# A change to a kernel

A Trainium2 kernel in Tile. Each change is traced through the code before it is run; then its result is given, and at the end why.

## The inputs

From the reference program:

~~~python
D_MODEL = 1024
BATCH = 1
SEQ = 1024
DEPTH = 1
CHUNK = 64
RET_HEADS = 4
RET_QK_DIM = 256
RET_V_DIM = 256
RET_QK = RET_HEADS * RET_QK_DIM
RET_V = RET_HEADS * RET_V_DIM
POOL_WINDOWS = (2, 4, 8, 16)
POOL_GROUPS = 4
POOL_GROUP_DIM = 256
POOL_WIDTH = POOL_GROUPS * POOL_GROUP_DIM
N_BRANCH = 2
IN_WIDTH = 2 * RET_QK + 2 * RET_V + POOL_WIDTH + N_BRANCH * D_MODEL
D_FF = 2816
ROPE_BASE = 10000.0
NORM_EPS = 1e-6
FFN_RES_WEIGHT = 0.5
kernel_name = "hybrid_retention_pool_macaron"
_drawn_inputs = setup_inputs
def setup_inputs(seed: int = 0) -> dict:
    key = jax.random.key(seed)
    ks = jax.random.split(key, 20)
    f32 = jnp.float32
    def nrm(k, shape, fan_in):
        return jax.random.normal(k, shape, f32) * (fan_in ** -0.5)
    def gain(k, shape):
        return 1.0 + 0.02 * jax.random.normal(k, shape, f32)
    return {
        "x": jax.random.normal(ks[0], (BATCH, SEQ, D_MODEL), f32),
        "norm_ffn1": gain(ks[1], (DEPTH, D_MODEL)),
        "ffn1_w_in": nrm(ks[2], (DEPTH, D_MODEL, 2 * D_FF), D_MODEL),
        "ffn1_w_out": nrm(ks[3], (DEPTH, D_FF, D_MODEL), D_FF),
        "norm_mix": gain(ks[4], (DEPTH, D_MODEL)),
        "w_in": nrm(ks[5], (DEPTH, D_MODEL, IN_WIDTH), D_MODEL),
        "gate_bias": 0.02 * jax.random.normal(ks[6], (DEPTH, N_BRANCH, D_MODEL), f32),
        "pool_w": nrm(ks[7], (DEPTH, POOL_GROUPS, POOL_GROUP_DIM, POOL_GROUP_DIM), POOL_GROUP_DIM),
        "pool_scale": gain(ks[8], (DEPTH, POOL_WIDTH)),
        "w_ret_up": nrm(ks[9], (DEPTH, RET_V, D_MODEL), RET_V),
        "w_pool_up": nrm(ks[10], (DEPTH, POOL_WIDTH, D_MODEL), POOL_WIDTH),
        "w_out": nrm(ks[11], (DEPTH, D_MODEL, D_MODEL), D_MODEL),
        "norm_ffn2": gain(ks[12], (DEPTH, D_MODEL)),
        "ffn2_w_in": nrm(ks[13], (DEPTH, D_MODEL, 2 * D_FF), D_MODEL),
        "ffn2_w_out": nrm(ks[14], (DEPTH, D_FF, D_MODEL), D_FF),
        "norm_final": gain(ks[15], (D_MODEL,)),
    }
def setup_inputs(seed=0):
    import zlib
    import numpy as np
    out = dict(_drawn_inputs(seed))
    spreads = {}
    factors = {'norm_ffn1': 5.562,
     'norm_mix': 3.919,
     'gate_bias': 8.0,
     'pool_scale': 20.9,
     'norm_ffn2': 21.38,
     'norm_final': 8.187}
    for name, (base, spread) in spreads.items():
        noise = np.random.default_rng([zlib.crc32(name.encode()), seed]).standard_normal(out[name].shape)
        drawn = base * np.exp(spread * noise) if base else spread * noise
        out[name] = __import__('jax').numpy.asarray(drawn.astype(out[name].dtype))
    for name, factor in factors.items():
        out[name] = (out[name] * factor).astype(out[name].dtype)
    return out
~~~

## The kernel

This version passes the check below. Parts that the changes do not touch are left out, as marked.

~~~python
from collections import deque
from contextlib import ExitStack, nullcontext
from itertools import chain
import numpy as np
import concourse.bass as bass
from concourse import mybir
from concourse._compat import with_exitstack
F32 = mybir.dt.float32
F32R = mybir.dt.float32r
BF16 = mybir.dt.bfloat16
AF = mybir.ActivationFunctionType
ALU = mybir.AluOpType
ADD, SUB, MUL = ALU.add, ALU.subtract, ALU.mult
P = 128
S = 1024
D = 1024
KT = D // P
H = S // 2
# ... lines 19 to 22 left out
HD = 256
CHUNK = 64
EPS = 1e-6
V_FFN1, V_MIX, V_FFN2, V_FINAL, V_SCALE, V_B0, V_B1, V_ONE = (i * KT for i in range(8))
NV = 8 * KT
C_ID, C_ONE, C_CNT, C_VDEC, C_DSQ, C_DEC = 0, P, 2 * P, 2 * P + 64, 2 * P + 96, 2 * P + 128
NC = 2 * P + 160
N_PS, N_SUM = 6, 2
N_MV, N_T4, N_RAW, N_WT, N_TL, N_C2 = 28, 9, 5, 3, 3, 6
# ... lines 32 to 35 left out
ORDER = [(o[0], int(o[1])) for o in
         "q0 k0 q1 t0 p0 t1 p1 t2 p2 t3 p3 t4 k1 t5 q2 t6 k2 t7 q3 g0 k3 g1 g2 g3".split()]
class Flow:
    def __init__(self):
        self.back, self.rate = deque(), 2
# ... lines 41 to 55 left out
    def until(self, ready):
        while not ready():
            self.back.popleft()()
    def add(self, *work):
        self.back.extend(work)
@with_exitstack
def block_kernel(ctx: ExitStack, tc, x, x_tok, vecs, f1_in, f1_out, w_in, w_v, pool_w, w_ret, w_pool, w_o,
# ... lines 63 to 65 left out
    tt = nc.vector.tensor_tensor
    stt = nc.vector.scalar_tensor_tensor
    act = nc.scalar.activation
    copy = nc.scalar.copy
    soon = tc.high_priority
    flow = Flow()
    cp = ctx.enter_context(tc.tile_pool(name="cp", bufs=1))
    sb = ctx.enter_context(tc.tile_pool(name="sb", bufs=1))
    ps = ctx.enter_context(tc.tile_pool(name="ps", bufs=N_PS, space=bass.MemoryType.PSUM))
    dr = ctx.enter_context(tc.tile_pool(name="dr", bufs=1, space=bass.MemoryType.DRAM))
    def mv(name):
        return sb.tile([P, 2, H], F32R, tag="mv", bufs=N_MV, name=name)
    def tl2(name):
        return sb.tile([P, 2, H], F32R, tag="tl", bufs=N_TL, name=name)
    def wt(name):
        return sb.tile([P, 2, 8, P], F32R, tag="wt", bufs=N_WT, name=name)
    def raw(name):
        return sb.tile([P, S], F32, tag="raw", bufs=N_RAW, name=name)
    def tl(name):
        return sb.tile([P, S], F32, tag="tl", bufs=N_TL, name=name)
    def t4(name):
        return sb.tile([P, S], F32, tag="t4", bufs=N_T4, name=name)
    def c2(name):
        return sb.tile([P, H], F32, tag="c2", bufs=N_C2, name=name)
    def bank(name):
        return ps.tile([P, H], F32, tag="ps", name=name)
    def sum_bank(name):
        return ps.tile([P, H], F32, tag="sum", bufs=N_SUM, name=name)
# ... lines 94 to 97 left out
    def half(t, j):
        return t[:, j * H : (j + 1) * H]
    def flat(w, j, n, at=0):
        return w[:, j, at : at + n].rearrange("p a b -> p (a b)")
    def split(hi, lo, src):
        copy(hi, src)
        tt(lo, src, hi.bitcast(F32), SUB)
    def split_scaled(hi, lo, src, by):
        act(hi, src, AF.Copy, scale=by)
# ... lines 107 to 111 left out
    def weights(src, name):
        w = wt(name)
        n = src.shape[-1] // P
        split(flat(w, 0, n), flat(w, 1, n), src)
        return w
    def mm3(dst, w, m, start, stop):
        mm(dst, w[0], m[0], start=start, stop=False, skip_group_check=True)
        mm(dst, w[0], m[1], start=False, stop=False, skip_group_check=True)
        mm(dst, w[1], m[0], start=False, stop=stop, skip_group_check=True)
    def parts(m, at=slice(None)):
        return m[:, 0, at], m[:, 1, at]
# ... lines 123 to 139 left out
    def inverse_root(sums, n, name, by=None):
        m = sums.shape[-1]
        def st(k):
            return sb.tile([P, 8], F32, tag="st", bufs=10, name=f"{name}{k}")[:, :m]
# ... lines 144 to 154 left out
        r = sb.tile([P, 8], F32, tag="rt", bufs=3, name=f"{name}r")[:, :m]
        tt(r, r1, t, MUL)
        if by is not None:
            tt(r, r, by[1], MUL)
        return r
    def token_sums(ssq, tiles, name):
        sums = bank(f"{name}sum")
        for k, j in enumerate(tiles):
# ... lines 163 to 165 left out
    def spread(r, name):
        n = r.shape[-1]
        b = bank(f"{name}b")[:, : n * P]
        dg = c2(f"{name}dg")[:, : n * P]
# ... lines 170 to 173 left out
    def spread_by_dma(r, name, dst):
        n = r.shape[-1]
        b = bank(f"{name}turned")[:n, :P]
        nc.tensor.transpose(b, r, ident)
        rows = c2(f"{name}rows")[:n, :P]
        copy(rows, b)
        line = dr.tile([n, P], F32, tag=f"{name}line", name=f"{name}line")
        load(line, rows)
        load(dst, line.rearrange("j p -> (j p)").unsqueeze(0).to_broadcast([P, n * P]))
    class Norm:
        def __init__(self, name):
            self.name, self.ssq, self.seen = name, None, set()
        def square(self, mt, tokens, src):
            if self.ssq is None:
                self.ssq = t4(f"{self.name}ssq")
            dst = self.ssq[:, tokens]
            if tokens.start not in self.seen:
                act(dst, src, AF.Square)
                self.seen.update(range(tokens.start, tokens.stop, HD))
            else:
                q = c2(f"{self.name}q{mt}_{tokens.start}")[:, : tokens.stop - tokens.start]
# ... lines 195 to 206 stand in the diff
                load(self.keep[mt][:, tokens], src)
            self.square(mt, tokens, src)
        def put(self, n, i, src, by=None):
            m = mv(f"{self.name}{n}{i}")
            if by is None:
                split(m[:, 0], m[:, 1], src)
            else:
                split_scaled(m[:, 0], m[:, 1], src, by)
            self.M[n, i] = m
        def g(self, mt, v=None):
            v = vec if v is None else v
            return v[:, self.gain + mt : self.gain + mt + 1]
# ... lines 219 to 222 left out
        def r22(self, i):
            R22 = self.tiles[i + 4, 1]
            act(R22, R22, AF.Copy, scale=self.g(i + 4))
        def t2(self, i):
            R11, R12, R22 = self.tiles[i, 0], self.tiles[i, 1], self.tiles[i + 4, 1]
            t1 = self.t1s[i] = c2(f"{self.name}t1{i}")
            tt(t1, R12, R11, SUB)
            stt(R11, t1, self.g(i, neg), R22, MUL, ADD)
            self.put("T2", i, R11)
        def t1(self, i):
            self.put("T1", i, self.t1s.pop(i), self.g(i))
        def t3(self, i):
            R12, R22 = self.tiles[i, 1], self.tiles[i + 4, 1]
            stt(R12, R12, self.g(i, neg), R22, MUL, ADD)
            self.put("T3", i, R12)
        def r21(self, i):
# ... lines 239 to 279 stand in the diff
            self.put("T4", i, R21)
        def work(self, *steps):
            for f in steps:
                for i in range(4):
                    flow.add(lambda f=f, i=i: f(i))
        def stats(self, sums=None):
            def go():
                r = inverse_root(sums if sums is not None else token_sums(self.ssq, range(8), self.name), D, self.name)
                self.r_tok = r
                rb = t4(f"{self.name}rb")
                spread_by_dma(r, self.name, rb)
                self.rb = rb
            flow.add(go)
        def operand(self, n, i):
            flow.until(lambda: (n, i) in self.M)
            return self.M[n, i]
        def rms(self):
            flow.until(lambda: self.rb is not None)
            return self.rb
    def none():
        pass
    def strassen(nx, src, outs, order, inner=False, ready=None):
        t, G = {}, [{} for _ in outs]
        width = len(outs) * H
        tag = outs[0][0]
        def fresh(n):
            return raw(f"{tag}{n}")[:, :width]
        def blocks():
            needs = {0: ("L11",), 1: ("L21", "L22"), 2: ("L21", "L22"), 3: ("L21", "L22"), 4: ("L12",), 5: ("L12",), 6: ("L22",)}
            for name in dict.fromkeys(name for n in order for name in needs[n]):
                t[name] = fresh(name)
                load(t[name], src[("L11", "L21", "L22", "L12").index(name)])
        def sums():
            if "S1" in t:
                return
            t["S1"] = fresh("S1")
            tt(t["S1"], t["L21"], t["L22"], ADD)
            t["S3"] = t.pop("L21")
            tt(t["S3"], t["L11"], t["S3"], SUB)
        def s2():
            if "S2" not in t:
# ... lines 321 to 326 stand in the diff
        def prep(n, make=None):
            def go():
                if ready is not None:
                    if n in ready:
                        two = [sb.tile([P, S], F32R, tag="raw", bufs=N_RAW, name=f"{tag}w{n}{j}") for j in range(2)]
                        t["w", n] = two
                        for j in range(2):
# ... lines 334 to 338 left out
                if make:
                    make()
                if n == "S2":
                    s2()
                t["w", n] = weights(t[n], f"{tag}w{n}")
            return go
        def prod(z, dst, w, m, start, stop):
            for i in range(4):
                k = 4 * z + i
# ... lines 348 to 355 stand in the diff
            g["a"] = bank(f"{name}a")
            prod(z, "a", "L11", "R11", True, False)
            g["b"] = sum_bank(f"{name}b")
            with soon():
                copy(g["b"], g["a"])
# ... lines 361 to 367 stand in the diff
                    outs[z][1]((1, 1), G[z]["b"], G[z]["p7"])
        def b5(z):
            prod(z, "b", "S1", "T1", False, False)
            G[z]["b5"] = True
            fourth(z)
        def b7(z):
# ... lines 374 to 385 stand in the diff
            ended(z)
        def b3(z):
            prod(z, "b", "S4", "R22", False, True)
            second(z)
        def b4(z):
            prod(z, "e", "L22", "T4", False, True)
            with soon():
                outs[z][1]((1, 0), G[z]["e"], G[z]["v"])
            ended(z)
        def ended(z):
            G[z]["ends"] = G[z].get("ends", 0) + 1
# ... lines 397 to 441 stand in the diff
            if ready is not None:
                return prep("L11")()
            blocks()
# ... lines 445 to 451 stand in the diff
        for k, p in enumerate(made):
            order = first if k == 0 else final if p is made[-1] else middle
            by = p(order, 0 < nx.within <= k)
# ... lines 455 to 464 stand in the diff
    def plain(M, nk, src, name, evac):
        t = {}
        for q in range(0, nk, 4):
            def prep(q=q):
                if q == 0:
                    r = raw(f"{name}raw")
                    load(r[:, : nk * P], src)
                    t["w"] = weights(r[:, : nk * P], f"{name}w")
            def body(q=q):
                if q == 0:
                    t["dst"] = [bank(f"{name}d{j}") for j in range(2)]
                for i in range(4):
                    w = parts(t["w"], q + i)
                    m = [parts(M(q + i)[j]) for j in range(2)]
                    first, final = q + i == 0, q + i == nk - 1
                    for j in range(2):
                        mm(t["dst"][j], w[0], m[j][0], start=first, stop=False)
                        mm(t["dst"][j], w[0], m[j][1], start=False, stop=False)
                    for j in range(2):
                        mm(t["dst"][j], w[1], m[j][0], start=False, stop=final)
                if q + 4 == nk:
                    evac(t["dst"])
# ... lines 487 to 501 stand in the diff
                    tt(dst, in0, half(nx.rb, j), MUL)
                    return
                else:
                    copy(dst, in0)
                if tile == 0:
                    flow.add(lambda: tt(dst, dst, half(nx.rms(), j), MUL))
            def end():
                gate, up = gate_up
                def swish():
                    act(gate, gate, AF.Silu)
                flow.add(lambda: tt(up, up, nx.rms(), MUL), swish, lambda: tt(up, gate, up, MUL))
                hid[g] = up
# ... lines 514 to 523 stand in the diff
                def w2():
                    tt(R12, R22, half(e["n"], 0), SUB)
                    load(R[k], lo)
                    load(T[k], hi)
                def w3():
# ... lines 529 to 536 stand in the diff
            return lambda *how: strassen(nx, [w[row, n, :, at] for n in range(4)], [group(g) for g in groups], *how)
        if not start:
            return in_turn(nx, (made(k, gs) for k, gs in enumerate(SWIGLU)))
        (g, other), *rest = SWIGLU_FIRST
# ... lines 541 to 547 stand in the diff
                if j == 0:
                    if i == 0:
                        w[o] = wt(f"{name}w{o}")
                    split(flat(w[o], 0, 4, 4 * i), flat(w[o], 1, 4, 4 * i), blocks[2 * o + i])
            def body():
                if i == 0:
                    t[o] = bank(f"{name}{o}{j}")
                for k in range(4):
                    mm3(t[o], parts(w[o], 4 * i + k), parts(nx.operand(("R11", "R12", "R21", "R22")[2 * i + j], k)),
                        i == 0 and k == 0, i == 1 and k == 3)
                if i == 1:
                    evac((o, j), t[o], None)
                    if (o, j) == (1, 1):
                        end()
            return prep, body
        return [step(o, i, j) for j in range(2) for i in range(2) for o in range(2)]
    ops_done = {}
    def ffn_out(ops, ready, w, res, name, sink, end, final=None, beside=iter(())):
        R, T, B, T4 = ops
# ... lines 567 to 581 left out
        def kept(store, k):
            store[k] = sb.tile([P, S], F32, tag="mv", bufs=N_MV, name=f"{name}s{len(store)}_{k}")[:, : wide(k)]
            return store[k]
        W = {}
        def weights_of(n, k, make):
# ... lines 587 to 596 left out
        def w2(k):
            L12 = block(3, k)
            tt(S2[k], L12, S2[k], SUB)
            return L12
        def p1(k):
# ... lines 602 to 610 left out
        def p6(k):
# ... lines 612 to 617 left out
        def p2(k):
# ... lines 619 to 622 left out
        def p7(k):
            return weights_of("p7", k, lambda: S3[k]), half(t["r"], 1)
        def p5(k):
            return weights_of("p5", k, lambda: S1[k]), both("T1", k, lambda z: B[z][:, :H])
        def p3(k):
            return weights_of("p3", k, lambda: S2[k]), both("R22", k, lambda z: T[z][:, H:])
        def p4(k):
            return weights_of("p4", k, lambda: block(2, k)), both("T4", k, lambda z: T4[z])
        bk = {}
        def step(n, f, k, where, start, after):
            o = {}
            def prep():
                o["w"], X = f(k)
                o["m"] = operand(X, f"{name}{n}m{k}")
            def body():
                if start and k == 0:
                    for i in range(4):
                        bk[where, i] = (sum_bank if where == "b" and i < N_SUM else bank)(f"{name}{n}{where}{i}")
                for i in range(4):
                    mm3(bk[where, i], parts(o["w"][0], o["w"][1] + i), parts(o["m"]), start and k == 0, k == FH - 1)
                    if k == FH - 1:
                        after(i)
                if (n, k) in BESIDE:
                    flow.add(*(f for _, f in zip(range(1), beside)))
            return prep, body
        def at(mt, tokens):
# ... lines 649 to 664 left out
        def onto(mt, j, where, i, last=True):
# ... lines 666 to 700 left out
        flow.rate = 1
# ... lines 702 to 704 left out
        flow.rate = 2
# ... lines 706 to 717 left out
        def near(k):
            def prep():
                l = both("L22", k, lambda z: w[2, z])
                r = both("T4", k, lambda z: T4[z])
                L[k], X[k] = (operand(v, f"{name}p4{n}{k}") for v, n in ((l, "w"), (r, "m")))
            def body():
                flow.rate = 1
                for i in range(4):
                    mm3(bk["b", i][:, :HD], parts(L[k], slice(i * P, (i + 1) * P)), parts(X[k], slice(0, HD)), False,
                        k == FH - 1)
                    if k == FH - 1:
                        q = at(i + 4, slice(0, HD))
                        with soon():
                            stt(q, bk["b", i][:, :HD], 0.5, q, MUL, ADD)
                        flow.add(lambda i=i, q=q: sink(i + 4, slice(0, HD), q))
                        if i == 3:
                            end(1, acc)
                if k in turns:
                    mt, z = turns[k]
                    final.turn(mt, z, [at(mt + i, slice(HD + z * P, HD + (z + 1) * P)) for i in range(4)])
            return prep, body
        turns = {2: (0, 0), 3: (0, 1), 5: (4, 0), 6: (4, 1)}
        banks = {}
        def far(z, ks):
            def body():
                flow.rate = 4
                if z not in banks:
                    banks[z] = sum_bank(f"{name}far{z}")
                for k in ks:
                    x = parts(X[k], slice(HD + z * P, HD + (z + 1) * P))
                    for n, (i, j) in enumerate(((0, 0), (0, 1), (1, 0))):
                        mm(banks[z], x[i], L[k][:, j], start=k == 0 and n == 0, stop=k == FH - 1 and n == 2,
                           skip_group_check=True)
                if k == FH - 1:
                    final.rows(z, banks[z])
            return none, body
        for k in range(FH):
            yield near(k)
# ... lines 756 to 762 stand in the diff
    def quarters(j, mts):
        for mt in mts:
            first.tiles[mt, j] = half(xt[mt], j)
            load(first.tiles[mt, j], x[mt, :, j * H : (j + 1) * H])
    load(lead[0], f1_in[0, 0, :, :H])
    quarters(0, range(4))
    load(lead[2], f1_in[0, 1, :, :H])
    load(lead[1], f1_in[0, 3, :, :H])
# ... lines 771 to 775 left out
    first.work(first.r11, first.r21, first.r12, first.r22, first.p22, first.t2, first.t1, first.t3, first.t4_)
    x_sums = sb.tile([P, 8], F32, tag="ss", bufs=2, name="x_sums")
# ... lines 778 to 781 left out
    for t in range(8):
        flow.add(lambda t=t: x_square(t))
    first.stats(x_sums)
    ops1 = spill("r", FH), spill("t", FH), spill("b", FH), spill("m", FH, H)
    h1, h2 = spill("h1", KT), spill("h2", KT)
# ... lines 787 to 789 left out
    def ffn1():
        for n, step in enumerate(ffn_in(first, f1_in, ops1, "a", lead)):
            flow.rate = 1 if n < 40 else 2
            yield step
        yield from ffn_out(ops1, ops_done["a"], f1_out, x, "b", mix.quarter, end1,
                           beside=forms_of_o)
    mix = Next("n2", V_MIX, h1)
    def end_of(nx):
        def end(part, acc):
            if part == 0:
                nx.work(nx.r11, nx.r22, nx.t2, nx.t1, nx.t3, nx.p22)
# ... lines 801 to 813 left out
    def project(kind, n):
# ... lines 815 to 817 left out
        def evac(which, in0, in1):
            if not pair:
                pair.extend((t4(f"{name}A"), t4(f"{name}B")))
            tile, j = which
            dst = half(pair[tile], j)
            if in1 is None:
                if scaled:
                    tt(dst, in0, half(mix.rms(), j), MUL)
                else:
                    copy(dst, in0)
                return
            tt(dst, in0, in1, ADD)
            if scaled:
                tt(dst, dst, half(mix.rms(), j), MUL)
# ... lines 832 to 848 left out
        def keep(dst):
# ... lines 850 to 857 left out
        def gate(i):
# ... lines 859 to 863 left out
        def window(i):
            win = 2 << n
# ... lines 866 to 882 left out
        def end():
# ... lines 884 to 891 left out
    def values(order, inner):
        L11, L21, L22, L12 = range(4)
        raws, w, b, U = {}, {}, {}, {}
# ... lines 895 to 898 left out
        def p1(h):
            raws["a", h] = block(L11, h)
            return raws["a", h]
        def p2(h):
            return block(L12, h)
        def p6(h):
# ... lines 905 to 909 left out
        def p5(h):
            return raws.pop(("S1", h))
        def p3(h):
# ... lines 913 to 917 left out
        def p7(h):
# ... lines 919 to 921 left out
        def p4(h):
# ... lines 923 to 936 left out
        def keep(o, j, key, t):
# ... lines 938 to 951 left out
        def onto(dst, where, src, *out):
            def go(t):
                tt(of(dst, t), b[where][t], of(src, t), ADD)
                if out:
                    flow.add(lambda: keep(*out, dst, t))
            return go
        def product(name, form, where, start, after):
            def prep(h):
                w[name, h] = weights(name(h), f"vw{len(w)}")
            def body(h):
                if start and h == 0:
                    b[where] = [bank(f"v{where}{t}") for t in range(4)]
                for t in range(4):
                    for k in range(2):
                        x = parts(mix.operand(form, 2 * h + k), slice(t * P, (t + 1) * P))
                        wk = [flat(w[name, h], j, 4, 4 * k) for j in range(2)]
                        dst = b[where][t]
                        mm(dst, x[0], wk[0], start=start and h == 0 and k == 0, stop=False, skip_group_check=True)
                        mm(dst, x[0], wk[1], start=False, stop=False, skip_group_check=True)
                        mm(dst, x[1], wk[0], start=False, stop=h == 1 and k == 1, skip_group_check=True)
                    if h == 1:
                        with soon():
                            after(t)
# ... lines 975 to 986 left out
        made = [pair(n) for n in range(len(ORDER) // 2)]
# ... lines 988 to 993 left out
        flow.rate = 2
    M = {}
    def pool(n):
        Mg, w = {}, []
        def prep():
            await_stored(f"p{n}")
            for i in range(2):
                r = t4(f"pl{n}{i}")
                load(r, pooled[2 * n + i])
                Mg[i] = [operand(half(r, j), f"pl{n}{i}{j}") for j in range(2)]
            r = c2(f"pw{n}")
            load(r, pool_w[n])
            w.append(weights(r, f"pw{n}"))
        def body():
            for i in range(2):
                mt = 2 * n + i
                dst = [bank(f"px{mt}{j}") for j in range(2)]
                for kt in range(2):
                    for j in range(2):
                        mm3(dst[j], parts(w[0], 2 * kt + i), parts(Mg[kt][j]), kt == 0, kt == 1)
                M[mt] = []
                for j in range(2):
                    m = mv(f"po{mt}{j}")
                    with soon():
                        split_scaled(m[:, 0], m[:, 1], dst[j], vec[:, V_SCALE + mt : V_SCALE + mt + 1])
                    M[mt].append(m)
# ... lines 1020 to 1022 left out
            def evac(dst, mt=mt):
                gt = raw(f"pg{mt}")
                await_stored(f"t{(KT + mt) // 2}")
                load(gt, gates[KT + mt])
                for j in range(2):
                    tt(half(gt, j), dst[j], half(gt, j), MUL)
                load(pm[mt], gt)
            yield from plain(M.get, KT, w_pool[mt], f"pu{mt}", evac)
    def fillers():
        for n, (prep, body) in enumerate(pools):
# ... lines 1033 to 1039 left out
    class Unit:
        def __init__(self, h, nh):
            self.h, self.nh, self.name = h, nh, f"{h}{nh}"
            self.st = None
# ... lines 1044 to 1054 left out
                self.dec = sb.tile([P, H], F32, tag="dec", bufs=1, name=f"dec{self.h}")
# ... lines 1056 to 1087 left out
            self.sa = sb.tile([P, 2, H], F32R, tag="t4", bufs=N_T4, name=f"sma{self.name}")
            self.sb = sb.tile([P, 2, HD], F32R, tag="c2", bufs=N_C2, name=f"smb{self.name}")
# ... lines 1090 to 1134 left out
                state = sb.tile([P, 2, H], F32R, tag="t4", bufs=N_T4, name=f"state{self.name}{z}")
# ... lines 1136 to 1145 left out
        def first(self, before):
# ... lines 1147 to 1151 left out
        def second(self):
            self.state = self.span(1, self.state, self.states)
            if self.nh == 1:
                r = inverse_root(self.ss, HD, f"ir{self.h}", (head(C_DSQ, self.h), head(C_DEC, self.h)))
                for nh in range(2):
                    for t in range(4):
                        sl = self.O[nh][:, t * HD : (t + 1) * HD]
                        act(sl, sl, AF.Copy, scale=col(r, 4 * nh + t))
# ... lines 1160 to 1176 left out
    def out_weights(k):
# ... lines 1178 to 1183 left out
        def keep(n, r):
            hi = sb.tile([P, S], F32R, tag="raw", bufs=N_RAW, name=f"oh{k}{n}")
            lo = r
            if n in ("S1", "S2"):
                lo = raw(f"ol{k}{n}")
# ... lines 1189 to 1201 left out
        def s4():
            tt(t["S"], block(3), t["S"], SUB)
            keep("S4", t["S"])
# ... lines 1205 to 1222 left out
    def retention():
# ... lines 1224 to 1229 left out
        def first(n):
            if n + 1 < len(units):
                after = units[n + 1]
# ... lines 1233 to 1244 left out
        for n, u in enumerate(units):
            yield none, lambda n=n: first(n)
# ... lines 1247 to 1255 left out
            if n + 1 < len(units):
                yield none, lambda n=n: turned(n + 1)
# ... lines 1258 to 1264 left out
    def group(i):
        pair, G, done = [], {}, []
        name = f"ru{i}"
        order = [(1, 1), (0, 0), (0, 1), (1, 0)] if i < 2 else [(0, 0), (1, 1), (1, 0), (0, 1)]
        def gate(which):
# ... lines 1270 to 1274 left out
        def evac(which, in0, in1):
# ... lines 1276 to 1290 left out
            done.append(which)
            forms = {(0, 0): [mg.r11], (1, 1): [mg.p22], (1, 0): [mg.r21]}.get(which, [])
            if which != (1, 0) and len({(0, 0), (0, 1), (1, 1)}.intersection(done)) == 3:
                forms += [mg.t2, mg.t3, mg.t1]
            if len(done) == 4:
                forms += [mg.t4_]
            flow.add(*(lambda f=f: f(i) for f in forms))
        return name, evac, none
    def output(i):
        pair = []
        name = f"wo{i}"
        def begun():
            if not pair:
                pair.extend(t4(f"{name}{z}") for z in range(2))
                for z in range(2):
                    load(pair[z], h1[i + 4 * z])
        def evac(which, in0, in1):
            begun()
            z, j = which
            mt, dst = i + 4 * z, half(pair[z], j)
            tt(dst, in0, dst, ADD)
            if in1 is not None:
                flow.add(lambda: tt(dst, dst, in1, ADD))
            flow.add(lambda: ffn2.quarter(mt, slice(j * H, (j + 1) * H), dst))
            if (z, j) == (0, 0):
                flow.add(lambda: ffn2.r11(i))
            if (z, j) == (1, 1):
                flow.add(lambda: ffn2.r22(i))
            if (z, j) == (0, 1):
                flow.add(lambda: ffn2.t2(i), lambda: ffn2.t1(i))
        def end():
            if i == 3:
                ffn2.work(ffn2.t3)
                ffn2.stats()
                ffn2.work(ffn2.r21, ffn2.p22, ffn2.t4_)
        return name, evac, end
    def merge():
        flow.rate = 4
        yield from in_turn(up, (lambda *how, n=n: strassen(up, [w_ret[n, k] for k in range(4)], [group(2 * n), group(2 * n + 1)], *how)
# ... lines 1330 to 1336 stand in the diff
        def __init__(self, name):
            super().__init__(name)
            self.O, self.before, self.sums, self.late = {}, {}, {}, []
        def quarter(self, mt, tokens, src):
            self.square(mt, tokens, src)
            act(src, src, AF.Copy, scale=fin_gain[:, mt : mt + 1])
        def tile(self, name):
            return sb.tile([P, S], F32, tag="mv", bufs=N_MV, name=f"{self.name}{name}")
        def small(self, name):
            return sb.tile([P, 8], F32, tag="st", bufs=10, name=f"{self.name}{name}")[:, :1]
        def turn(self, first, z, tiles):
            if not self.O:
                self.gain = self.tile("gain")
                load(self.gain, gain_row.to_broadcast([P, D]))
                self.O.update((z, self.tile(f"o{z}")) for z in range(2))
            b = bank(f"{self.name}turn{first}{z}")
            for i, t in enumerate(tiles):
                nc.tensor.transpose(b[:, i * P : (i + 1) * P], t, ident)
            if first:
                self.before[z] = c2(f"{self.name}before{z}")
                copy(self.before[z], b)
                return
            junk = c2(f"{self.name}junk{z}")
            s = self.sums[z] = sb.tile([P, 8], F32, tag="far", bufs=2, name=f"far{z}")
            act(junk, b, AF.Square, accum_out=col(s, 0))
            stt(half(self.O[z], 0), b, -0.5, half(self.gain, 0), MUL, MUL)
            nc.vector.tensor_scalar(col(s, 2), col(s, 0), 1.0 / D, EPS, MUL, ADD)
        def rows(self, z, b):
            o, s, h = self.O[z], self.sums[z], c2(f"{self.name}h{z}")
            junk = c2(f"{self.name}junkb{z}")
            with soon():
                stt(h, b, 0.5, self.before[z], MUL, ADD)
                act(junk, h, AF.Square, accum_out=col(s, 1))
                stt(half(o, 1), h, -0.5, half(self.gain, 1), MUL, MUL)
# ... lines 1371 to 1376 left out
        def root(self, sums, name, plus=None):
            m = sums.shape[-1]
            def st(k):
                return sb.tile([P, 8], F32, tag="st", bufs=10, name=f"{name}{k}")[:, :m]
# ... lines 1381 to 1389 left out
        def end(self, part, acc):
            tokens = (slice(H, S), slice(0, HD))[part]
            name, j, at = f"fin{part}", tokens.start // H, {}
# ... lines 1393 to 1409 left out
    def second():
        for n, step in enumerate(ffn_in(ffn2, f2_in, ops2, "c")):
            flow.rate = 1 if n < 14 else 2
            yield step
# ... lines 1414 to 1416 left out
def tables():
# ... lines 1418 to 1425 left out
    same, later = c // CHUNK == m // CHUNK, c // CHUNK > m // CHUNK
# ... lines 1427 to 1431 left out
    for w in range(4):
        at = C_CNT + 16 * w
        consts[:, at : at + 16] = 1.0 / np.minimum(np.arange(16) + 1.0, 2.0 * 2**w)
    n = np.arange(P)[:, None] + P * np.arange(8)[None, :] - H
    for h, g in enumerate(lg):
        at = 8 * h
# ... lines 1438 to 1441 left out
def lay_out(i):
# ... lines 1443 to 1445 left out
    def quads(w, groups):
        t = tiles(w).reshape(-1, P, 2, H)
        at = ((0, 0), (1, 0), (1, 1), (0, 1))
        return np.stack([np.stack([np.concatenate([t[g[o], :, i] for g in groups[n : n + 2]], axis=1) for o, i in at])
                         for n in range(0, len(groups), 2)])
    def columns(w):
        t = w.reshape(2, 2, 2, P, 2, H)
        at = ((0, 0), (1, 0), (1, 1), (0, 1))
        return np.stack([t[i, :, :, :, o].transpose(0, 2, 1, 3).reshape(2, P, S) for o, i in at])
    def halves(w):
# ... lines 1456 to 1458 left out
    first = {"q": 0, "k": KT, "g": 3 * KT, "p": 4 * KT, "t": 5 * KT}
# ... lines 1460 to 1483 left out
def kernel(**inputs):
# ... lines 1485 to 1489 left out
    args = [nc.dram_tensor(f"in_{n}", a.shape, F32, kind="ExternalInput").ap() for n, a in arrays.items()]
    args.append(nc.dram_tensor("out_0", (KT, P, S), F32, kind="ExternalOutput").ap())
# ... lines 1492 to 1498 left out
~~~

## The check

Each version is built for the chip and then run in the instruction-level simulator with its race detector on. The run must end, and the outputs must be finite and agree with the reference within bounds. A version can fail by a data race, a semaphore race, a deadlock, NaN or inf, wrong values, a read of memory that it has not written, or a refusal by the build. The simulator fills memory that was never written with NaN and refuses most reads of bytes that still belong to an earlier tile. Tile gives a tile its slot at its first write; tiles of one tag take their slots in the order in which the code first writes them, while other ready work may be reordered; a deadlock over slots is found when the kernel is built.

## Change 1, to the kernel above

~~~diff
--- before.py
+++ after.py
@@ -195,12 +195,11 @@
                 act(q, src, AF.Square)
                 tt(dst, dst, q, ADD)
     class Next(Norm):
-        def __init__(self, name, gain, keep=None, within=2):
+        def __init__(self, name, gain, keep=None, within=2, deep=("R22",)):
             super().__init__(name)
-            self.within = within
+            self.within, self.deep = within, deep
             self.gain, self.keep = gain, keep
             self.M, self.tiles, self.t1s, self.rb = {}, {}, {}, None
-            self.raws = {}
         def quarter(self, mt, tokens, src):
             self.tiles[mt, tokens.start // H] = src
             if self.keep is not None:
@@ -239,41 +238,35 @@
             self.put("R21", i, self.tiles[i + 4, 0], self.g(i + 4))
         def p22(self, i):
             self.put("R22", i, self.tiles[i + 4, 1])
-        def inner(self, n):
+        def inner(self, which, n):
             near, far = slice(0, HD), slice(HD, H)
-            R = [self.M["R22", i] for i in range(4)]
+            R = [self.M[which, i] for i in range(4)]
             at = {"x11": (0, near), "x12": (0, far), "x21": (2, near), "x22": (2, far), "t3": (0, far)}
-            form = lambda x: [(R[at[x][0] + z], at[x][1]) for z in range(2)]
-            def less(d, a, b):
-                tt(d, a[0], b[0], SUB)
-                q = c2(f"{self.name}less{len(self.raws)}")[:, :HD]
-                tt(q, a[1], b[1], SUB)
-                tt(d, d, q, ADD)
-            def less_whole(d, a, t):
-                tt(d, a[0], t, SUB)
-                tt(d, d, a[1], ADD)
-            def part(x, z):
-                m, sl = form(x)[z]
-                return tuple(v.bitcast(F32) for v in parts(m, sl))
-            halves = near, far
+            blocks = lambda x: [parts(R[at[x][0] + z], at[x][1]) for z in range(2)]
+            form = lambda x: self.M["in", which, x] if x[0] == "t" and x != "t3" else blocks(x)
+            x, a, b = (("t1", "x12", "x11"), ("t2", "x22", "t1"), ("t4", "x21", "t2"), ("t3", "x22", "x12"))[n]
             if n == 0:
-                for x in ("x11", "x21", "x22"):
-                    self.M["in", x] = form(x)
-            name, make = (("t1", lambda d, z: less(d, part("x12", z), part("x11", z))),
-                          ("t2", lambda d, z: less_whole(d, part("x22", z), self.raws["t1"][:, halves[z]])),
-                          ("t4", lambda d, z: less_whole(d, part("x21", z), self.raws["t2"][:, halves[z]])),
-                          ("t3", lambda d, z: less(d, part("x22", z), part("x12", z))))[n]
-            t = self.raws[name] = c2(f"{self.name}{name}")
-            for z in range(2):
-                make(t[:, halves[z]], z)
-            if name == "t3":
-                for z, (m, sl) in enumerate(form("t3")):
-                    split(*parts(m, sl), t[:, halves[z]])
-                self.M["in", "t3"] = form("t3")
+                for y in ("x11", "x21", "x22"):
+                    self.M["in", which, y] = blocks(y)
+            if x == "t3":
+                made = blocks(x)
+            elif which == "R22":
+                m = tl2(f"{self.name}{which}{x}")
+                made = [parts(m, near), parts(m, far)]
             else:
-                m = tl2(f"{self.name}{name}")
-                split(m[:, 0], m[:, 1], t)
-                self.M["in", name] = [(m, near), (m, far)]
+                m = [sb.tile([P, H], F32R, tag="c2", bufs=N_C2, name=f"{self.name}{which}{x}{j}") for j in range(2)]
+                made = [tuple(v[:, t] for v in m) for t in (near, far)]
+            t = sb.tile([P, H], F32, tag="dec", bufs=1, name=f"{self.name}{which}{x}d")
+            for d, f, p, q in zip((t[:, near], t[:, far]), made, form(a), form(b)):
+                (p0, p1), (q0, q1) = (tuple(v.bitcast(F32) for v in r) for r in (p, q))
+                tt(d, p1, q1, SUB)
+                tt(d, d, p0, ADD)
+                tt(d, d, q0, SUB)
+                if x == "t3":
+                    split(*f, d)
+            if x != "t3":
+                split(*((m[:, 0], m[:, 1]) if which == "R22" else m), t)
+            self.M["in", which, x] = made
         def t4_(self, i):
             R21, T2 = self.tiles[i + 4, 0], self.tiles[i, 0]
             stt(R21, R21, self.g(i + 4), T2, MUL, SUB)
@@ -321,6 +314,8 @@
                 t["S2"] = t.pop("L11")
                 tt(t["S2"], t["S1"], t["S2"], SUB)
         def s4():
+            if "S4" in t:
+                return
             s2()
             t["S4"] = t["S2"]
             tt(t["S4"], t["L12"], t["S4"], SUB)
@@ -348,8 +343,8 @@
                 two = t["w", w]
                 two = [v[:, k * P : (k + 1) * P] for v in two] if isinstance(two, list) else parts(two, k)
                 mm3(G[z][dst], two, parts(nx.operand(m, i)), start and i == 0, stop and i == 3)
-        def u(z, n):
-            G[z][n] = c2(f"{outs[z][0]}{n}")
+        def u(z, n, which=None):
+            G[z][n] = outs[z][3](which) if len(outs[z]) > 3 else c2(f"{outs[z][0]}{n}")
             return G[z][n]
         def b1(z):
             g, name = G[z], outs[z][0]
@@ -361,7 +356,7 @@
         def b6(z):
             prod(z, "b", "S2", "T2", False, False)
             with soon():
-                copy(u(z, "v"), G[z]["b"])
+                copy(u(z, "v", (1, 0)), G[z]["b"])
         def fourth(z):
             if "b5" in G[z] and "p7" in G[z]:
                 with soon():
@@ -374,12 +369,11 @@
             G[z]["e"] = bank(f"{outs[z][0]}e")
             prod(z, "e", "S3", "T3", True, False)
             with soon():
-                copy(u(z, "p7"), G[z]["e"])
+                copy(u(z, "p7", (1, 1)), G[z]["e"])
             fourth(z)
         def b2(z):
             prod(z, "a", "L12", "R21", False, True)
-            with soon():
-                outs[z][1]((0, 0), G[z]["a"], None)
+            top(z)
         def second(z, extra=None):
             with soon():
                 outs[z][1]((0, 1), G[z]["b"], extra)
@@ -397,45 +391,51 @@
             if G[z]["ends"] == 2:
                 outs[z][2]()
         near, far = slice(0, HD), slice(HD, H)
-        def prep_inner():
-            s4()
-            a = t["S4"]
-            o = t["L12"] if ("w", "L12") in t else fresh("in")
-            a0, a1, b0, b1 = (a[:, n * HD : (n + 1) * HD] for n in range(4))
-            d0, d1, e0, e1 = (o[:, n * HD : (n + 1) * HD] for n in range(4))
-            tt(d0, b0, b1, ADD)
-            tt(d1, d0, a0, SUB)
-            tt(e0, a0, b0, SUB)
-            tt(e1, a1, d1, SUB)
-            wa, wo = weights(a, f"{tag}wS4"), weights(o, f"{tag}win")
-            t["in"] = {"p1": (wa, 0), "p2": (wa, 2), "p4": (wa, 6), "p5": (wo, 0), "p6": (wo, 2), "p7": (wo, 4),
-                       "p3": (wo, 6)}
-        def small(dst, n, x, start):
-            w, k = t["in"][n]
-            flow.until(lambda: ("in", x) in nx.M)
-            for z, (m, at) in enumerate(nx.M["in", x]):
-                mm3(dst, parts(w, k + z), parts(m, at), start and z == 0, z == 1)
-        def body_inner():
-            x, y = bank(f"{tag}x")[:, near], bank(f"{tag}y")[:, near]
-            ea, eb = c2(f"{tag}ea"), c2(f"{tag}eb")
-            A, B = G[0]["b"], G[1]["b"]
-            small(x, "p1", "x11", True)
+        def prep_inner(n, form):
+            def go():
+                s4()
+                a = t[n]
+                w = weights(a, f"{tag}w{n}")
+                a0, a1, b0, b1 = (a[:, n * HD : (n + 1) * HD] for n in range(4))
+                tt(b1, b0, b1, ADD)
+                tt(b0, a0, b0, SUB)
+                tt(a0, b1, a0, SUB)
+                tt(a1, a1, a0, SUB)
+                o = weights(a, f"{tag}w{n}in")
+                t["in", form] = {"p1": (w, 0), "p2": (w, 2), "p4": (w, 6), "p5": (o, 6), "p6": (o, 0), "p7": (o, 4),
+                                 "p3": (o, 2)}
+            return go
+        def body_inner(form, onto, which, after):
+            def small(dst, n, x, start):
+                w, k = t["in", form][n]
+                flow.until(lambda: ("in", form, x) in nx.M)
+                for z, m in enumerate(nx.M["in", form, x]):
+                    mm3(dst, parts(w, k + z), m, start and z == 0, z == 1)
+            def body():
+                x, y = bank(f"{tag}x{form}")[:, near], bank(f"{tag}y{form}")[:, near]
+                ea, eb = (u(z, f"{'ab'[z]}{form}", which) for z in range(2))
+                A, B = (G[z][onto] for z in range(2))
+                small(x, "p1", "x11", True)
+                with soon():
+                    copy(ea[:, near], x)
+                small(A[:, near], "p2", "x21", False)
+                small(y, "p5", "t1", True)
+                small(x, "p6", "t2", False)
+                with soon():
+                    copy(ea[:, far], x)
+                    tt(ea[:, far], y, ea[:, far], ADD)
+                small(A[:, far], "p3", "x22", False)
+                small(B[:, near], "p4", "t4", False)
+                after(0, ea)
+                small(x, "p7", "t3", False)
+                with soon():
+                    copy(eb[:, near], x)
+                    tt(eb[:, far], y, eb[:, near], ADD)
+                after(1, eb)
+            return body
+        def top(z, extra=None):
             with soon():
-                copy(ea[:, near], x)
-            small(A[:, near], "p2", "x21", False)
-            small(y, "p5", "t1", True)
-            small(x, "p6", "t2", False)
-            with soon():
-                copy(ea[:, far], x)
-                tt(ea[:, far], y, ea[:, far], ADD)
-            small(A[:, far], "p3", "x22", False)
-            small(B[:, near], "p4", "t4", False)
-            second(0, ea)
-            small(x, "p7", "t3", False)
-            with soon():
-                copy(eb[:, near], x)
-                tt(eb[:, far], y, eb[:, near], ADD)
-            second(1, eb)
+                outs[z][1]((0, 0), G[z]["a"], extra)
         def steps(f, body):
             return [(none if z else f, lambda z=z: body(z)) for z in range(len(outs))]
         def first_prep():
@@ -445,7 +445,11 @@
             t["w", "L11"] = weights(t["L11"], f"{tag}wL11")
         by = [steps(first_prep, b1), steps(prep("S2", sums), b6), steps(prep("S1", sums), b5),
               steps(prep("S3", sums), b7), steps(prep("L12"), b2), None, steps(prep("L22"), b4)]
-        by[5] = [(prep_inner, body_inner)] if inner else steps(prep("S4", s4), b3)
+        by[5] = steps(prep("S4", s4), b3)
+        if inner and "R22" in nx.deep:
+            by[5] = [(prep_inner("S4", "R22"), body_inner("R22", "b", (0, 1), second))]
+        if inner and "R21" in nx.deep:
+            by[4] = [(prep_inner("L12", "R21"), body_inner("R21", "a", (0, 0), top))]
         return by
     def in_turn(nx, made, first=range(7), middle=(0, 3, 1, 4, 2, 5, 6), final=(0, 1, 3, 2, 5, 4, 6), apart=0):
         made = list(made)
@@ -455,10 +459,11 @@
             late = apart if p is made[-1] else 0
             for z, n in enumerate(order[: 7 - late]):
                 if (k + 1, z) == (nx.within, 1):
-                    flow.add(*(lambda i=i: nx.inner(i) for i in range(3)))
+                    flow.add(*(lambda i=i, f=f: nx.inner(f, i) for f in nx.deep for i in range(3)))
                 yield from by[n]
-                if (k + 1, n) == (nx.within, 5):
-                    yield none, lambda: flow.add(lambda: nx.inner(3))
+                for f, m in (("R22", 5), ("R21", 4)):
+                    if (k + 1, n) == (nx.within, m) and f in nx.deep:
+                        yield none, lambda f=f: flow.add(lambda: nx.inner(f, 3))
             for z in range(2):
                 for n in order[7 - late :]:
                     yield by[n][z]
@@ -487,15 +492,19 @@
             yield prep, body
     def ffn_in(nx, w, ops, name, start=None):
         R, T, B, T4 = ops
-        hid = {}
+        hid, working = {}, []
         def group(g):
             gate_up = []
-            def evac(which, in0, in1):
+            def place(which):
                 if not gate_up:
+                    flow.until(lambda: not working)
                     new = tl if start and g == 0 else t4
                     gate_up.extend((new(f"{name}g{g}"), new(f"{name}u{g}")))
                 tile, j = which
-                dst = half(gate_up[tile], j)
+                return half(gate_up[tile], j)
+            def evac(which, in0, in1):
+                tile, j = which
+                dst = place(which)
                 if in1 is not None:
                     tt(dst, in0, in1, ADD)
                 elif tile == 0 and nx.rb is not None:
@@ -514,10 +523,11 @@
                 k = g % FH
                 if g < FH:
                     return
+                working.append(k)
                 lo, hi, e = hid.pop(k), up, {}
                 R11, R12, R21, R22 = half(lo, 0), half(lo, 1), half(hi, 0), half(hi, 1)
                 def w1():
-                    e["n"], e["m"] = t4(f"{name}n{k}"), c2(f"{name}m{k}")
+                    e["n"], e["m"] = t4(f"{name}n{k}"), half(gate, 0)
                     tt(half(e["n"], 0), R12, R11, SUB)
                     tt(half(e["n"], 1), R22, R12, SUB)
                     load(B[k], e["n"])
@@ -529,8 +539,9 @@
                     tt(e["m"], R21, R12, SUB)
                     load(T4[k], e["m"])
                     done.add(k)
+                    working.remove(k)
                 flow.add(w1, w2, w3)
-            return f"{name}{g}_", evac, end
+            return f"{name}{g}_", evac, end, place
         done = ops_done.setdefault(name, set())
         def made(row, groups):
             at = slice(0, S) if len(groups) == 2 else slice(H, S)
@@ -541,7 +552,7 @@
         rows = [made(n + 1, gs) for n, gs in enumerate(rest)]
         return chain(plain_group(nx, start, *group(g)),
                      in_turn(nx, [rows[0], made(0, [other]), *rows[1:]], (0, 4, 1, 2, 3, 5, 6)))
-    def plain_group(nx, blocks, name, evac, end):
+    def plain_group(nx, blocks, name, evac, end, place):
         t, w = {}, {}
         def step(o, i, j):
             def prep():
@@ -756,7 +767,7 @@
         for z in range(2):
             for n in range(0, FH, 3):
                 yield far(z, range(n, min(n + 3, FH)))
-    first = Next("n1", V_FFN1, within=3)
+    first = Next("n1", V_FFN1, within=3, deep=("R22", "R21"))
     xt = {mt: t4(f"x{mt}") for mt in range(KT)}
     ra, rb = raw("ra"), raw("rb")
     lead = half(ra, 0), half(ra, 1), half(rb, 0), half(rb, 1)
@@ -1330,7 +1341,7 @@
                                 for n in range(2)), middle=(0, 3, 1, 4, 2, 6, 5), final=(0, 3, 1, 4, 2, 6, 5), apart=2)
         yield from in_turn(mg, (lambda *how, n=n: strassen(mg, o_forms[n], [output(2 * n), output(2 * n + 1)], *how, ready=({'L11', 'L12'}, ())[n])
                                 for n in range(2)), first=(0, 4, 3, 1, 2, 6, 5), final=(0, 4, 3, 1, 2, 5, 6), apart=0)
-    ffn2 = Next("n3", V_FFN2, h2)
+    ffn2 = Next("n3", V_FFN2, h2, deep=("R22", "R21"))
     ops2 = spill("r2", FH), spill("t2", FH), spill("b2", FH), spill("m2", FH, H)
     class Last(Norm):
         FAR = slice(HD, H)
~~~

### Trace

1. Hunks in order.
 - `Next.__init__`: adds `deep`, drops `raws`.
 - `inner(which, n)`: nested forms for R22 (tag "tl") or R21 (two "c2" F32R tiles each), with scratch in tag "dec", `bufs=1`.
 - `s4`: returns early on a second call.
 - `u`: takes its tile from `outs[z][3]` if present, else c2.
 - `b6`, `b7`: name a target quarter. `b2` goes through `top`.
 - `prep_inner`/`body_inner`: parametrised; weight sums built in place in `t[n]`; two wt tiles per form; banks x, y per form.
 - `by[4]`, `by[5]` and `in_turn`: choose and schedule by `deep`.
 - `ffn_in`: adds `place` and `working`; `e["m"]` moves to `half(gate, 0)`; `plain_group` takes a fourth item.
 - `first` and `ffn2`: `deep=("R22", "R21")`.

2. Algebra of `inner`. The table gives t1 = x12−x11, t2 = x22−t1, t4 = x21−t2, t3 = x22−x12, as the removed code did. Each is d = (p1−q1)+p0−q0, the sum of hi and lo parts. `form("t1")` finds `M["in", which, "t1"]`, a list of two (hi, lo) pairs, written at the end of n=0. For t3, `made` is the block of x12 itself. Half z is fully read into d before `split(*f, d)` overwrites it, and f belongs to the same z. R22's M tiles and the c2 tiles are F32R, so the matmul operands keep their type.

3. Is x12 overwritten while still needed? `inner(f, 3)` is added only after `by[5]` or `by[4]` of product k+1 == within has run its bodies, in `first` and `ffn2` the last use of the whole R22 or R21. `inner(f, 0..2)` was queued at z == 1 of that product, and `flow` pops from the left. So t1 reads the old x12. Later `strassen` products have `0 < nx.within <= k`, hence the nested form.

4. In-place weights. Quarters sit at columns a0=0, a1=256, b0=512, b1=768, that is 128-blocks 0, 2, 4, 6. After the four `tt`: b1=b0+b1 (S1), b0=a0−b0 (S3), a0=S1−a0 (S2), a1=a1−S2 (S4). The map p5→6, p7→4, p6→0, p3→2 agrees. `w` is split from `a` before the sums, and Tile tracks those reads.

5. `prep_inner("L12", ...)` calls `s4()` early, and `s4` turns the S2 tile into S4. Could S2's weights then be made from S4? Middle order is (0,3,1,4,2,5,6): step 1 (S2) prepares before step 4. Final order (0,1,3,2,5,4,6) also puts 1 before 4. Only the start order (0,4,1,...) has 4 first, and that is k=0, where `inner` is false (within=3). L12 is overwritten only after `s4` has read it, and the later S4 prep meets `if "S4" in t: return`. S1 and L22 are untouched, so the weights are right.

6. Aliasing through `place`. v occupies (1,0), p7 (1,1), ea/eb (0,1) or (0,0). Each is consumed by an evac whose dst is the same half: `tt(dst, in0, in1, ADD)` with in1 equal to dst, same addresses element by element. v's consumer is b4's evac of (1,0); p7's is `fourth`; nothing else reads either. `eb[far]` reads y and `eb[near]`, not ea, so finishing ea first does no harm. With `extra` present, (0,0) misses the immediate scaling branch but receives `flow.add(... nx.rms() ...)`, ahead of `swish` in the queue. The up tile is scaled whole after both ends.

7. `half(gate, 0)` as `e["m"]`: queue order is swish, `tt(up, gate, up)`, w1, w2, w3, so gate is dead before w3 writes it. `flow.until(lambda: not working)` always finds w3 queued, since `end` appends to `working` and adds w1..w3 in one call. The deque cannot run dry there.

8. c2 slots. R21's t1, t2, t4 take 2 each, 6 in all, equal to N_C2 = 6, and stay live to the last product of `ffn_in`. Any other c2 first write within that span whose result a later product needs would deadlock. In `ffn_in` u, ea, eb go through `place`, and `e["m"]` has left c2. The t1s, ssq squares and `spread_by_dma` rows sit earlier in the flow queue than the inner items. `ffn_out`'s squares come after and merely wait. The former six-slot pressure is thus closed by `len(outs[z]) > 3`.

9. t4 (9 slots) at the start of `ffn2`: eight pair tiles plus ssq fill it. b6 now writes up0 and up1 before `stats` writes rb. up0 can take ssq's slot after the token sums; up1 and rb wait for `t4_`. Does `t4_` need rb? `stt(R21, R21, self.g(i + 4), T2, MUL, SUB)` does not, nor do r21, t3 or p22. The pair tiles therefore drain, and rb follows. In steady state rb, four gate/up tiles and one n make 6; the preceding group's w3 has been emitted before new tiles, so only DMAs hold the rest.

10. PSUM: "ps" holds a0, a1, e0, e1 plus x, y = 6 = N_PS; b0, b1 use the two sum slots. The second form's x, y follow the first's evacuation. Token sums and the turned bank also fit beside a and e. Groups p1 open with start; additions to a and b use `start=False` on live bits, and x, y are separate banks, so no clearing reaches another group.

11. wt (3 slots): in the final order two nested steps adjoin, wanting 4 if prep runs one ahead. The fourth write then waits for S4's matmuls, which need none of the later tiles; ready work overtakes it. tl: three tiles for R22; the tl up of group 0 goes through w1..w3 queued before the inner items, and its tl gate is last read by `tt(up, gate, up)`.

12. dec: each scratch dies at its split, and mix's inner items precede the retention units' `dec` in code order. `within` for `up` and `mg`, and project's tuple, are left out. A whole c2 tile given to `split` needs `bitcast` on a tile; tiles already take `rearrange` (`line.rearrange`), so this looks legal.

13. Weighing: no fault was found. The riskiest access is the six c2 tiles held through `ffn_in`, closed by `place` and `half(gate, 0)`; next is the earlier t4 first write in step 9, closed because `t4_` needs no rb. The forecast is a pass, with slot deadlock the main residual risk.

Verdict before the run: it passes the check (chance of passing: 80 in 100).

### Result

The version passed the check.

## Why change 1 passed

A near version deadlocked:

~~~text
DeadlockException: Deadlock detected!
Tile dec1_10194 (needed by I-10195, InstDMACopy from kernel.py::95) is waiting for a slot of tag 'dec' of pool 'sb' (bufs=1); all of that tag's slots are held by dec0_9485.
Tile n1R22t4_1219 (needed by I-1220, InstTensorTensor from kernel.py::262) is waiting for a slot of tag 'tl' of pool 'sb' (bufs=3); all of that tag's slots are held by au0_379, n1R22t1_1178, n1R22t2_1189.
Tile an0_1112 (needed by I-1113, InstTensorTensor from kernel.py::525) is waiting for a slot of tag 't4' of pool 'sb' (bufs=9); all of that tag's slots are held by ag11_564, ag12_836, ag13_1028, au11_565, au12_837, au13_1029, au1_583, au2_1012, n1rb_951.
[cut]
~~~

From that version to this one:

~~~diff
--- before.py
+++ after.py
@@ -257,12 +257,14 @@
                 m = [sb.tile([P, H], F32R, tag="c2", bufs=N_C2, name=f"{self.name}{which}{x}{j}") for j in range(2)]
                 made = [tuple(v[:, t] for v in m) for t in (near, far)]
-            for (hi, lo), p, q in zip(made, form(a), form(b)):
-                d = lo.bitcast(F32)
-                (p0, p1), (q0, q1) = (tuple(v.bitcast(F32) for v in f) for f in (p, q))
+            t = sb.tile([P, H], F32, tag="dec", bufs=1, name=f"{self.name}{which}{x}d")
+            for d, f, p, q in zip((t[:, near], t[:, far]), made, form(a), form(b)):
+                (p0, p1), (q0, q1) = (tuple(v.bitcast(F32) for v in r) for r in (p, q))
                 tt(d, p1, q1, SUB)
                 tt(d, d, p0, ADD)
                 tt(d, d, q0, SUB)
-                copy(hi, d)
-                tt(lo, d, hi.bitcast(F32), SUB)
+                if x == "t3":
+                    split(*f, d)
+            if x != "t3":
+                split(*((m[:, 0], m[:, 1]) if which == "R22" else m), t)
             self.M["in", which, x] = made
         def t4_(self, i):
@@ -313,4 +315,6 @@
                 tt(t["S2"], t["S1"], t["S2"], SUB)
         def s4():
+            if "S4" in t:
+                return
             s2()
             t["S4"] = t["S2"]
@@ -489,9 +493,10 @@
     def ffn_in(nx, w, ops, name, start=None):
         R, T, B, T4 = ops
-        hid = {}
+        hid, working = {}, []
         def group(g):
             gate_up = []
             def place(which):
                 if not gate_up:
+                    flow.until(lambda: not working)
                     new = tl if start and g == 0 else t4
                     gate_up.extend((new(f"{name}g{g}"), new(f"{name}u{g}")))
@@ -519,4 +524,5 @@
                 if g < FH:
                     return
+                working.append(k)
                 lo, hi, e = hid.pop(k), up, {}
                 R11, R12, R21, R22 = half(lo, 0), half(lo, 1), half(hi, 0), half(hi, 1)
@@ -534,4 +540,5 @@
                     load(T4[k], e["m"])
                     done.add(k)
+                    working.remove(k)
                 flow.add(w1, w2, w3)
             return f"{name}{g}_", evac, end, place
~~~

The weakest place is tag "t4", nine slots. Groups 11 to 13 need `e["n"], e["m"] = t4(f"{name}n{k}"), half(gate, 0)` in `w1` before `lo`, `up` and `gate` can be released, and `w1` to `w3` wait in `flow`. `place` now first-writes a new group's tiles as early as `b6`, or `b7` where the order puts step 3 ahead of step 1. `flow.until(lambda: not working)` stops that: before a new pair is created, every queued `w1` to `w3` is emitted, so each `n` tile takes its slot ahead of the new gates and ups.

The near version lacked that line together with `working.append(k)` and `working.remove(k)`. It also lacked the "dec" scratch in `inner` and the guard in `s4`, neither of which takes or frees a t4 slot. Its message shows an0 waiting while nine t4 tiles hold all slots: six gate and up tiles of groups 11, 12 and 13, then au1, au2 and n1rb. The an0 write is in `w1`, and ag11, au11 and au0 are read by `w1` to `w3`, so they could not be released.

The "tl" line follows from it: n1R22t4 waits for au0, which `w2` still has to store. The "dec" line names retention's tiles and is likely downstream too.

The rule, that a tile takes its slot at first write in code order and a slot cycle is found when the kernel is built, comes from the settled rules and the message.

The near version's missing `if "S4" in t` would also make a second `s4()` subtract twice; not run.

On a chip. No chip run of this version is shown, and a pass in the simulator leaves that open.

The trace in hindsight. Step 9 decided it with "the preceding group's w3 has been emitted before new tiles", resting on step 7's sound reading of `working`.

Step 9's "rb, four gate/up tiles and one n make 6" is not shown: `hid[g] = up` keeps an up until its partner group, and whether that partner is in the same pair depends on `SWIGLU`, which is left out. The message shows au1 and au2 held, but in the first FFN and without the `working` line, so it does not give the count for `ffn2`. "Only DMAs hold the rest" is open for the same reason.

Step 13 put the main risk on the six c2 tiles; the near run met t4 instead.

Step 12 guessed at `bitcast` on a tile and at mix's order; the pass settles that both build. Step 5's `s4` reading is right, and the passing version has that guard. Its "Only the start order" does not hold for `mg`: `merge` also puts 4 ahead of 1 there, which is harmless because the diff gives R21 in `deep` only to `first` and `ffn2`.

To carry over. When a change first-writes tiles of a shared tag earlier, list every holder, including those kept in dictionaries for queued work, and find the line that emits the releasing work before the new first write.
